# A change to a kernel

A Trainium2 kernel in Tile. Each change is traced through the code before it is run; then its result is given, and at the end why.

## The inputs

From the reference program:

~~~python
D_MODEL = 1024
BATCH = 1
SEQ = 256
DEPTH = 2
CHUNK = 64
Q_BLOCK = 128
NORM_EPS = 1e-6
NEG_INF = -1e30
N_EVEN = (DEPTH + 1) // 2
N_ODD = DEPTH // 2
RWKV_HEAD_DIM = 64
RWKV_WIDTH = D_MODEL // 2
RWKV_HEADS = RWKV_WIDTH // RWKV_HEAD_DIM
DECAY_LORA = 64
ICLR_LORA = 64
GATE_LORA = 160
RWKV_GN_EPS = 1e-5 * RWKV_HEAD_DIM
RWKV_SPLITS = (RWKV_WIDTH, 2 * RWKV_WIDTH, 3 * RWKV_WIDTH,
               3 * RWKV_WIDTH + DECAY_LORA, 3 * RWKV_WIDTH + DECAY_LORA + ICLR_LORA)
RWKV_COLS = 3 * RWKV_WIDTH + DECAY_LORA + ICLR_LORA + GATE_LORA
S5_WIDTH = D_MODEL - RWKV_WIDTH
S5_GROUP = 16
S5_GROUPS = S5_WIDTH // S5_GROUP
S5_STATE = 64
S5_DT_MIN = 1e-3
S5_DT_MAX = 1e-1
IN_COLS = RWKV_COLS + S5_WIDTH
MIX_WIDTH = RWKV_WIDTH + S5_WIDTH
DIFF_HEAD_DIM = 64
DIFF_V_DIM = 2 * DIFF_HEAD_DIM
DIFF_HEADS = D_MODEL // DIFF_V_DIM
DIFF_WIDTH = DIFF_HEADS * DIFF_V_DIM
MEM_LEN = 256
MEM_HEADS = 4
MEM_HEAD_DIM = D_MODEL // MEM_HEADS
D_FF = 2816
N_EXPERTS = 8
TOP_K = 2
def setup_inputs(seed=0):
    out = dict(first_inputs(seed))
    for name, value in second_inputs(seed + 1).items():
        if name != "x":
            out[name + "_2"] = value
    return out
def setup_inputs(seed=0):
    import zlib
    import numpy as np
    out = dict(_drawn_inputs(seed))
    spreads = {}
    factors = {'norm_xattn': 4.273,
     'norm_mem': 4.042,
     'xa_q_gain': 4.222,
     'xa_k_gain': 3.902,
     'rw_k_k': 8.0,
     's5_lam_re': 64.0,
     's5_b_glu': 2.932,
     'da_lam_q1': 4.105,
     'norm1_g_2': 5.443,
     'q_norm_g_2': 48.912,
     'k_norm_g_2': 44.296,
     'sg_norm_g_2': 64.0,
     'norm2_g_2': 21.605,
     'moe_b_router': 4.763,
     'sg_b_2': 8.0}
    for name, (base, spread) in spreads.items():
        noise = np.random.default_rng([zlib.crc32(name.encode()), seed]).standard_normal(out[name].shape)
        drawn = base * np.exp(spread * noise) if base else spread * noise
        out[name] = jnp.asarray(drawn.astype(out[name].dtype))
    for name, factor in factors.items():
        out[name] = (out[name] * factor).astype(out[name].dtype)
    return out
~~~

## The kernel

This version passes the check below. Parts that the changes do not touch are left out, as marked.

~~~python
import math
from contextlib import ExitStack
import numpy as np
import concourse.bass as bass
import concourse.tile as tile
from concourse import mybir
from concourse.masks import make_identity
F32 = mybir.dt.float32
F32R = mybir.dt.float32r
I32 = mybir.dt.int32
U32 = mybir.dt.uint32
AF = mybir.ActivationFunctionType
ALU = mybir.AluOpType
AX = mybir.AxisListType.X
# ... lines 15 to 29 left out
XI, XP = 8, ('A', None)
# ... lines 31 to 33 left out
NE = 6
NP = 2
# ... lines 36 to 59 left out
def layout(I, phases):
    A = {}
    cols, off = [], {}
    def col(name, v):
        v = np.asarray(v, np.float32).reshape(-1, 128).T
        off[name] = (sum(c.shape[1] for c in cols), v.shape[1])
        cols.append(v)
    def dup(v):
        return np.concatenate([v, v])
    A["x"] = tok(I["x"][0])
    A["mem"] = tok(I["mem"][0])
    for l in range(2):
        for n in ("norm_mix", "norm_xattn", "norm_mem", "norm_ffn"):
            col(n + str(l), I[n][l])
        for n in ("xa_q_gain", "xa_k_gain"):
            col(n + str(l), I[n][l])
# ... lines 76 to 84 left out
    zb = {"WA": w[:, 1536:1664], "G0": w[:, 1664:1792], "G1": np.concatenate([w[:, 1792:1824], pad], 1),
          "Z": np.zeros((1024, 128), np.float32)}
    mu = I["rw_mu"][0]
    mub = {"WA": mu[1536:1664], "G0": mu[1664:1792], "G1": np.concatenate([mu[1792:], pad[0]])}
# ... lines 89 to 92 left out
        zb["u" + str(i)] = w[:, 1824 + i * 128:1824 + i * 128 + 128]
    A["w_z"] = s_tiles([zb[n] for n in ZB])
    col("mu", np.concatenate([mub[n] for n in ZB if n in mub]))
    for n in ("w0", "a0", "k_k", "k_a", "ln_w", "ln_b"):
        col("rw_" + n, I["rw_" + n][0])
    col("rw_r_k", I["rw_r_k"][0].reshape(512))
    A["wau"] = np.concatenate([I["rw_w_up"][0], I["rw_a_up"][0]], 0)
    A["gu0"] = np.ascontiguousarray(I["rw_g_up"][0, :128])
    A["gu1"] = np.ascontiguousarray(I["rw_g_up"][0, 128:])
    sx, tx = np.arange(64)[:, None], np.arange(64)[None, :]
# ... lines 103 to 109 stand in the diff
    A["rwc"] = np.concatenate([a.astype(np.float32) for a in rwc], 1)
    def gpl(a):
        return np.ascontiguousarray(a.reshape(16, 2, 64).transpose(1, 2, 0)).reshape(128, 16)
    s5 = [gpl(I["s5_lam_re"][0]), gpl(I["s5_lam_im"][0]),
          gpl(np.repeat(I["s5_log_dt"][0][:, None], 64, 1))]
    A["s5l"] = np.concatenate(s5, 1)
    def bd(a):
        o = np.zeros((2, 64, 16, 2, 16), np.float32)
        for i in range(2):
            o[i, :, :, i] = a.reshape(16, 2, 64, 16)[:, i].transpose(1, 0, 2)
        return o.reshape(128, 512)
    A["s5b"] = np.concatenate([bd(I["s5_b_re"][0]), bd(I["s5_b_im"][0])], 1)
    A["s5c"] = np.concatenate([bd(I["s5_c_re"][0].transpose(0, 2, 1)), bd(I["s5_c_im"][0].transpose(0, 2, 1))], 1)
    col("s5_d", I["s5_d"][0])
    col("s5_b_glu", I["s5_b_glu"][0])
# ... lines 125 to 128 left out
    col("da_q_gain", dup(I["da_q_gain"][0]))
    col("da_k_gain", dup(I["da_k_gain"][0]))
    col("da_sub_gain", I["da_sub_gain"][0])
    for n in ("q1", "k1", "q2", "k2"):
        col("lam_" + n, np.concatenate([I["da_lam_" + n][0], np.zeros(64, np.float32)]))
    q, k = np.arange(256)[:, None], np.arange(256)[None, :]
    d = np.where(k // 64 <= q // 64, -np.abs(q - k), NEG).astype(np.float32)
    A["dist"] = np.ascontiguousarray(np.concatenate([d[:128, :128], d[128:]], 1))
# ... lines 137 to 140 left out
    cs = np.concatenate([np.cos(ar), np.cos(ar), np.cos(ac), np.cos(ac)], 1)
    sn = np.concatenate([-np.sin(ar), np.sin(ar), -np.sin(ac), np.sin(ac)], 1)
    A["rope"] = np.concatenate([tok(cs), tok(sn)], 2).astype(np.float32)
    def swap(v):
        return v.reshape(2, 2, 16)[:, ::-1].reshape(64)
    for l in range(2):
        col("norm1_" + str(l), I["norm1_g_2"][l])
        col("norm2_" + str(l), I["norm2_g_2"][l])
        col("sg_b" + str(l), I["sg_b_2"][l])
        for i in range(3):
            col("conv%d_%d" % (l, i), I["conv_w_2"][l, i])
            col("fconv%d_%d" % (l, i), I["ffn_conv_w_2"][l, i])
        qg, kg = I["q_norm_g_2"][l], I["k_norm_g_2"][l]
        A["rows%d" % l] = np.ascontiguousarray(np.broadcast_to(
            np.concatenate([qg, swap(qg), kg, swap(kg), I["sg_norm_g_2"][l]]), (128, 512)))
# ... lines 156 to 162 left out
    for e in range(8):
        g, u = m_tiles(I["moe_w_gate"][0, e]), m_tiles(I["moe_w_up"][0, e])
        d = d_tiles(I["moe_w_down"][0, e])
        mt.append(np.concatenate([np.stack([a.reshape(7, 2, 128, 2048) for a in (g, u, d)], 1).reshape(42, 128, 2048)]))
    A["w_moe"] = np.concatenate(mt)
# ... lines 168 to 170 left out
    A["cols"] = np.ascontiguousarray(np.concatenate(cols, 1))
# ... lines 172 to 174 left out
def build(tc, dram, off, out, phases):
    nc = tc.nc
    ctx = ExitStack()
    cp = ctx.enter_context(tc.tile_pool(name="cp", bufs=1))
    wp = None
# ... lines 180 to 183 left out
    ps_i, pace, rounds, ready, nxt, rq, raw_i = 0, None, 0, None, None, None, -1
    V, S, G, T = nc.vector, nc.scalar, nc.gpsimd, nc.tensor
    def psA(shape=(128, 512), tag=None):
        nonlocal ps_i
        ps_i += 1
        return pp.tile(list(shape), F32, tag=tag or "AD"[ps_i % 2], name="psA", bufs=2)
    def psB(shape=(128, 512)):
        return pp.tile(list(shape), F32, tag="B", name="psB", bufs=2)
    def psC(shape=(128, 512)):
        return pp.tile(list(shape), F32, tag="C", name="psC", bufs=2)
# ... lines 194 to 200 left out
    def col(name, i=0):
        o, n = off[name]
        return cols[:, o + i:o + i + 1]
# ... lines 204 to 206 left out
    ident = cp.tile([128, 128], F32, name="ident")
    make_identity(nc, ident)
    np_ = ctx.enter_context(tc.tile_pool(name="np", bufs=1, side="right", reuse_waits="tile"))
    def wt(name, i):
        nonlocal raw_i
# ... lines 212 to 216 left out
        for j in range(2):
            s = slice(j * 1024, j * 1024 + 1024)
# ... lines 219 to 223 left out
                raw = q.tile([128, rawc], F32, tag="raw", name="raw", bufs=b)
                nc.sync.dma_start(raw, src if rawc == 2048 else src[:, s])
            if rawc == 1024:
                r = slice(0, 1024)
            hi = wp.tile([128, 1024], F32R, tag="whi", name="whi", bufs=nw)
            lo = wp.tile([128, 1024], F32R, tag="wlo", name="wlo", bufs=nw)
            S.copy(hi, raw[:, r])
            V.tensor_tensor(lo, raw[:, r], hi.bitcast(F32), op=ALU.subtract)
            h2.append((hi, lo))
        def cut(o, n):
            hi, lo = h2[o // 1024]
            return hi[:, o % 1024:o % 1024 + n], lo[:, o % 1024:o % 1024 + n]
        return cut
    def drive(*gens, bg=iter(()), slow=iter(()), every=1):
        nonlocal rounds
        gens = list(gens)
        while gens:
# ... lines 241 to 248 left out
            if pace is None:
                next(bg, None)
            else:
                with tc.issue_after(pace.ins):
                    next(bg, None)
    def every(g, n):
        while True:
            for _ in range(n):
                next(g, None)
            yield
    def every_n(g, n):
        i = 0
        for _ in g:
# ... lines 262 to 264 left out
    def idle(n):
        for _ in range(n):
            yield
    def chain(*fns):
        for f in fns:
            yield from f
    def mm3(ps, ah, al, bh, bl, st, sp):
        T.matmul(ps, ah, bh, start=st, stop=False)
        T.matmul(ps, ah, bl, start=False, stop=False)
        T.matmul(ps, al, bh, start=False, stop=sp)
    def rsqrt(x, n, eng=None, pool=None):
# ... lines 276 to 280 left out
        V.tensor_scalar(t.bitcast(I32), x.bitcast(I32), 1, None, op0=ALU.logical_shift_right)
        V.tensor_scalar(y.bitcast(I32), t.bitcast(I32), -1.0, 1597463007.0, op0=ALU.mult, op1=ALU.add)
        V.tensor_scalar(xm, x, -0.5, None, op0=ALU.mult)
        for _ in range(3):
# ... lines 285 to 298 left out
        V.tensor_scalar(x2, x2, eps, None, op0=ALU.add)
# ... lines 300 to 303 left out
    def split(hi, lo, src, scale=None):
# ... lines 305 to 324 left out
    def norm_part(nm, x, n, t):
        hi, lo, ss, gain, tag = nm[:5]
        ts = slice(t * 128, t * 128 + 128)
        ps = psA((128, 4, 128), tag)
# ... lines 329 to 351 left out
    def norm_end(nm):
        hi, lo, ss, gain, tag = nm[:5]
# ... lines 354 to 376 left out
        ps = psC((128, 2, 128))
# ... lines 378 to 384 left out
        ps = [psA(tag=tag) for _ in range(2)]
# ... lines 386 to 435 left out
    def mem_kv(l, tag, st, xp=None):
        m = [wp.tile([128, 1024], F32, tag="raw", name="mem", bufs=nraw) for _ in range(2)] if rawc == 1024 else None
        if m is None:
            m2 = wp.tile([128, 2, 1024], F32, tag="raw", name="mem", bufs=nraw)
# ... lines 440 to 450 left out
        def heads_T(c, kn, ks):
            for t in range(2):
                for a in range(2):
                    s = slice(a * 256, a * 256 + 256)
                    V.tensor_scalar(kn[t][:, s], kn[t][:, s], ks[t][:, a:a + 1], None, op0=ALU.mult)
                pt = psC((128, 4, 128))
                for b in range(4):
                    T.transpose(pt[:, b], kn[t][:, b * 128:(b + 1) * 128], ident)
                for b in range(2):
                    S.activation(kT[:, 4 * c + b:4 * c + 4:2, t * 128:t * 128 + 128], pt[:, b::2], AF.Copy,
                                 scale=gk[:, b:b + 1])
# ... lines 462 to 486 left out
    def open_kv(l):
        mem_ctx[l] = ExitStack()
        mem_pools[l] = mem_ctx[l].enter_context(
            tc.tile_pool(name="kv%d" % l, bufs=1, side="right", reuse_waits="tile"))
# ... lines 491 to 507 left out
    def xattn(l):
# ... lines 509 to 512 left out
        def attn(c):
# ... lines 514 to 527 left out
            pT = ap.tile([128, 2, 2, 256], F32, tag="pT", name="pT", bufs=2)
# ... lines 529 to 554 left out
            for b2 in range(2):
                po = psA((128, 2, 256), XP[c]) if XP[c] else psB((128, 2, 256))
# ... lines 557 to 567 left out
    def diff_attn():
# ... lines 569 to 573 left out
        G.tensor_scalar(dr, dist, 1.0, None, op0=ALU.mult)
# ... lines 575 to 627 left out
        def attn(c):
            qT, kT, v = qkvs[c]
            po = [psA((128, 4, 128), "A") for _ in range(2)]
            for i2 in range(2):
                pts = [psC((128, 3, 128)) for _ in range(2)]
                for t in range(2):
                    n = 128 * (t + 1)
                    sc = [psB((128, 2, 256)) for _ in range(2)]
                    for x in range(2):
# ... lines 637 to 639 left out
                        for a in range(2):
                            g = slice(64 * a, 64 * a + 64)
                            pm = T.matmul(sc[a][:, x, :n], qT[g, i, t * 128:t * 128 + 128], kT[g, i, :n],
# ... lines 643 to 659 left out
                    for x in range(2):
                        for m in range(t + 1):
                            pm = T.transpose(pts[x][:, t + m], p[:, 0, x, m * 128:(m + 1) * 128], ident)
                    yield pm
                for x in range(2):
                    i = 2 * i2 + x
                    at = ap.tile([128, 3, 128], F32, tag="at", name="at", bufs=2)
# ... lines 667 to 670 left out
                    pm = T.matmul(po[1][:, i], at[:, 2], v[:, 1, hs], start=False, stop=True)
# ... lines 672 to 683 left out
            for t in range(2):
# ... lines 685 to 687 left out
                for i in range(4):
                    pm = T.transpose(pt[:, i], on[:, i], ident)
# ... lines 690 to 692 left out
        def paced(g):
            nonlocal pace
            for pm in g:
                pace = None
                yield
        tags, qkvs = [None], {}
        for _ in qkv(0):
            pass
        tags[0] = "D"
        pace = None
# ... lines 703 to 708 left out
        pace = None
        drive(paced(attn(1)), bg=every(kv, R1))
        drive(kv)
        pace = None
# ... lines 713 to 716 left out
        S.activation(o, ps, AF.Copy, scale=w[1])
# ... lines 718 to 720 left out
    def block2(l):
# ... lines 722 to 759 left out
        for b2 in range(2):
            pt = psC((128, 2, 2, 128))
            for a in range(2):
                for t in range(2):
                    b = 2 * b2 + a
                    T.transpose(pt[:, a, t], q[:, t, b * 128:(b + 1) * 128], ident)
            S.copy(qT[:, 2 * b2:2 * b2 + 2].rearrange("p a t -> p (a t)"), pt.rearrange("p a t c -> p (a t c)"))
        kr = ap.tile([128, 2, 128], F32, name="bkr")
# ... lines 768 to 770 left out
        for t in range(2):
            S.copy(kr[:, t], psk[t][:, :128])
            S.activation(v[:, t], psk[t][:, 128:256], AF.Copy, scale=rm[t])
            S.activation(su[:, t], psk[t][:, 256:], AF.Copy, scale=rm[t])
        r = head_norm([kr[:, t] for t in range(2)], rm, 2, 64)
        for t in range(2):
            rk = ap.tile([128, 2, 64], F32, tag="rk", name="rk", bufs=2)
            rotate(rk, kr[:, t], 1, t, 2)
            for g in range(2):
                S.activation(k[:, t, g], rk[:, g, None].to_broadcast([128, 2, 64]), AF.Copy, scale=r[t][:, g:g + 1])
        kT = ap.tile([128, 2, 256], F32, name="bkT")
        def attn():
            pt = psC((128, 2, 2, 128))
            for g in range(2):
                for t in range(2):
                    T.transpose(pt[:, g, t], k[:, t, g].rearrange("p d c -> p (d c)"), ident)
            S.copy(kT.rearrange("p g t -> p (g t)"), pt.rearrange("p g t c -> p (g t c)"))
            yield
            def soft(g, t):
                sc = [psB((128, 2, 256)) if t == 0 else psA((128, 2, 256), "D") for _ in range(2)]
                for b in range(2):
                    for x in range(2):
                        r = slice(64 * x, 64 * x + 64)
# ... lines 794 to 799 left out
                for x in range(2):
                    V.tensor_reduce(nm[:, x], sc[x], axis=AX, op=ALU.max, negate=True)
                    V.tensor_tensor(nb[:, x], nm[:, x], rr[:, x], op=ALU.mult)
                    for b in range(2):
                        S.activation(p[:, x, b], sc[x][:, b], AF.Exp, bias=nb[:, x, b:b + 1],
                                     scale=rr[:, x, b:b + 1], accum_out=sm[:, x, b:b + 1])
# ... lines 806 to 811 left out
            pTs = [ap.tile([128, 4, 2, 256], F32, tag="bpT", name="bpT", bufs=2) for _ in range(2)]
            def turn(g, t, p):
                for x in range(2):
                    pt = psC((128, 2, 2, 128))
                    for b in range(2):
                        for m in range(2):
                            T.transpose(pt[:, b, m], p[:, x, b, m * 128:(m + 1) * 128], ident)
                    V.tensor_copy(pTs[g][:, x::2, :, t * 128:(t + 1) * 128], pt)
                    yield
            def out(g):
                po = psB((128, 2, 256))
                for b in range(2):
                    for x in range(2):
                        for m in range(2):
                            T.matmul(po[64 * x:64 * x + 64, b], v[:, m, 64 * g:64 * g + 64], pTs[g][:, 2 * b + x, m],
                                     start=m == 0, stop=m == 1)
                s = slice(2 * g, 2 * g + 2)
                split(mh[:, s].rearrange("p a t -> p (a t)"), ml[:, s].rearrange("p a t -> p (a t)"),
                      po.rearrange("p a t -> p (a t)"))
            pend = []
            for u in [(g, t) for g in range(2) for t in range(2)] + [None, None]:
# ... lines 833 to 835 left out
                if len(pend) > 1 or not u and pend:
                    e = pend.pop(0)
                    yield from turn(*e)
# ... lines 839 to 841 left out
        def rest():
# ... lines 843 to 846 left out
            for t in range(2):
                S.copy(vr[:, t], pss[t][:, :256])
                S.activation(cb[:, t], pss[t][:, 256:], AF.Copy, scale=rm[t])
# ... lines 850 to 854 left out
            for t in range(2):
                S.activation(cx[:, t], psx[t][:, 256:], AF.Copy, scale=rm[t])
                V.scalar_tensor_tensor(cx[:, t], psx[t][:, :256], rm[t], cx[:, t], op0=ALU.mult, op1=ALU.mult)
            go = ap.tile([128, 2, 256], F32, name="bgo")
            pg = psC((128, 2, 4, 64))
# ... lines 860 to 862 left out
            for t in range(2):
                V.tensor_tensor(go[:, t].rearrange("p (a b) -> p a b", a=4), pg[:, t],
                                colr("sg_b%d" % l)[:, :, None].to_broadcast([128, 4, 64]), op=ALU.add)
                V.tensor_tensor(go[:, t], go[:, t], su[:, t], op=ALU.mult)
            yield
            pt = psC((128, 2, 2, 128))
            for b in range(2):
                for t in range(2):
                    T.transpose(pt[:, b, t], go[:, t, b * 128:(b + 1) * 128], ident)
# ... lines 872 to 874 left out
            for b in range(2):
                pt = psC((128, 2, 2, 128))
                for t in range(2):
                    T.transpose(pt[:, 0, t], cx[:, t, b * 128:(b + 1) * 128], ident)
                    T.transpose(pt[:, 1, t], cb[:, t, b * 128:(b + 1) * 128], ident)
# ... lines 880 to 887 left out
    def mix0():
        nonlocal junk_at
        with tc.tile_pool(name="z", bufs=1, reuse_waits="tile") as zp:
# ... lines 891 to 905 left out
            with tc.tile_pool(name="rw", bufs=1, reuse_waits="tile") as rp:
# ... lines 907 to 912 left out
                with tc.tile_pool(name="s5prep", bufs=1, reuse_waits="tile") as sp:
                    s5c = s5_prep(zp, sp)
                def s5():
                    zx.close()
                    sp = s5x.enter_context(tc.tile_pool(name="s5", bufs=1, side="right", reuse_waits="tile"))
                    yield from s5_table(sp, s5c)
                    yield from s5_main(sp, s5c, yab, uT)
                rwkv(rp, zpair, yab, uT, rrow, s5())
                s5x.close()
            with tc.tile_pool(name="mo", bufs=1, reuse_waits="tile") as sp:
# ... lines 923 to 930 left out
    def rwkv(rp, zpair, ya, uT, rrow, s5g):
        def load(name, n, rows=128):
            t = rp.tile([rows, n], F32, name=name)
            S.dma_start(t, dram(name))
            return t
        rwc = load("rwc", 962)
        wau, gu0, gu1 = load("wau", 512), load("gu0", 512), load("gu1", 512, 32)
        mAR, lm, eye = rwc[:, :128], rwc[:, 128:512], rwc[:, 512:576]
        smask, hsel, hblk = rwc[:, 576:832], rwc[:, 832:834], rwc[:, 834:962]
        om = rp.tile([128, 15], F32, name="om")
        V.tensor_scalar(om, colr("mu"), -1.0, 1.0, op0=ALU.mult, op1=ALU.add)
        oka = rp.tile([128, 4], F32, name="oka")
        V.tensor_scalar(oka, colr("rw_k_a"), -1.0, 1.0, op0=ALU.mult, op1=ALU.add)
        hw0 = rp.tile([128, 8], F32, name="hw0")
# ... lines 945 to 950 stand in the diff
            return lm[:, j * 64:(j + 1) * 64][:, None, :].to_broadcast([128, 4, 64])
        def e(name, shape=(128, 256)):
            return rp.tile(list(shape), F32, tag="e", name=name, bufs=NE)
        def t2(name, shape, n=2):
            return mp.tile(list(shape), F32, tag=name, name=name, bufs=n)
        def t3(name, shape, n=2):
            return rp.tile(list(shape), F32, tag=name, name=name, bufs=n)
        def shift(n, ps, o):
            i = blocks.index(n)
            zs = e("zs")
            V.tensor_tensor(zs, ps, rrow, op=ALU.mult)
            S.activation(o, zs, AF.Copy, scale=om[:, i:i + 1])
            V.scalar_tensor_tensor(o[:, 1:], zs[:, :255], col("mu", i), o[:, 1:], op0=ALU.mult, op1=ALU.add)
            return o
        z = {}
        def zgen():
            for i in range(len(ZB) // 2):
                for r in zpair(i):
                    if r is not None:
# ... lines 970 to 973 left out
                        else:
                            o = rp.tile([128, 256], F32, tag="z" + m[0], name="z" + m, bufs={"W": 1, "G": 2, "v": 4}.get(m[0], 3))
# ... lines 976 to 978 left out
                            elif m[0] == "G":
                                S.activation(o, o, AF.Tanh, scale=0.5)
                                G.tensor_scalar(o, o, 0.5, 0.5, op0=ALU.mult, op1=ALU.add)
                    yield
        zg = zgen()
        nonlocal junk_at
        junk_at = (rp, 256)
        kv = mem_kv(0, "D", rp)
        mctx = ExitStack()
        def need(n):
# ... lines 989 to 1009 stand in the diff
        st = {}
        def ew(p):
            wa = need("WA")
            k, r, v = need("k%d" % p), need("r%d" % p), need("v%d" % p)
            ps = slice(p * 128, p * 128 + 128)
            pw = psB((128, 256))
            T.matmul(pw, wau[:64, ps], wa[:64], start=True, stop=True)
            pa = psB((128, 256))
            T.matmul(pa, wau[64:, ps], wa[64:], start=True, stop=True)
            th = e("th")
            S.activation(th, pw, AF.Tanh, scale=0.5, bias=hw0[:, p:p + 1])
            G.tensor_scalar(th, th, 1.0, None, op0=ALU.add)
            kq, sq = e("kq"), e("sq")
            S.activation(sq, k, AF.Square, scale=col("rw_k_k", p))
            S.activation(kq, k, AF.Copy, scale=col("rw_k_k", p))
            a = e("a")
            S.activation(a, pa, AF.Tanh, scale=0.5, bias=hw0[:, 4 + p:5 + p])
            G.tensor_scalar(a, a, 0.5, 0.5, op0=ALU.mult, op1=ALU.add)
            pn = psC((128, 2, 2))
# ... lines 1029 to 1032 left out
            D = t3("D", (128, 4, 65), 4)
            G.memset(D[:, :, 0:1], 1.0)
            S.activation(D[:, :, 1:], ch(th), AF.Exp, scale=cdec)
            S.activation(th, th, AF.Exp, scale=-cdec)
            n2 = t3("n2", (128, 4))
            V.tensor_scalar(n2, pn.rearrange("p a b -> p (a b)"), 1e-24, None, op0=ALU.max)
            rn = rsqrt(n2, 4)
            yield from idle(EI)
            V.tensor_copy(sq.rearrange("p (a b) -> p a b", a=4), rn[:, :, None].to_broadcast([128, 4, 64]))
            pb = psC((128, 2, 128))
            for t in range(2):
# ... lines 1044 to 1052 stand in the diff
            t1 = e("t1")
            V.tensor_scalar(t1, a, col("rw_k_a", p), oka[:, p:p + 1], op0=ALU.mult, op1=ALU.add)
            V.tensor_tensor(t1, t1, k, op=ALU.mult)
            kt = t3("kt", (128, 256), NP)
            V.tensor_tensor(kt, t1, th, op=ALU.mult)
            yield
            V.scalar_tensor_tensor(t1, r, col("rw_r_k", p), t1, op0=ALU.mult, op1=ALU.mult)
            pv = psC((128, 256))
            T.matmul(pv, hblk, t1, start=True, stop=True)
            V.tensor_tensor(ya[:, p], pv, v, op=ALU.mult)
            st[p] = (D, KR, b, kt, v)
# ... lines 1064 to 1114 stand in the diff
                if j == 0:
                    VB = fill0()
                elif j == 1:
                    KT, X = fill1()
                elif j == 2:
                    fill2()
# ... lines 1121 to 1167 stand in the diff
            V.tensor_reduce(ms[:, 4:], cq, axis=AX, op=ALU.add)
# ... lines 1169 to 1179 stand in the diff
            ps = slice(p * 128, p * 128 + 128)
            T.matmul(pg, gu0[:, ps], z["G0"], start=True, stop=False)
            T.matmul(pg, gu1[:, ps], need("G1")[:32], start=False, stop=True)
            V.tensor_tensor(ya[:, p], ya[:, p], pg, op=ALU.mult)
            yield
        def slow():
            while "u3" not in z or len(z) < 19:
                yield
            yield from s5g
        def zrest():
            for _ in zg:
# ... lines 1191 to 1194 left out
        mp = mctx.enter_context(tc.tile_pool(name="mat", bufs=1, reuse_waits="tile"))
# ... lines 1196 to 1200 left out
    def gb(x, n=32):
        return x[:, :, None].to_broadcast([128, 16, n])
    def s5_prep(zp, sp):
# ... lines 1204 to 1231 left out
        V.scalar_tensor_tensor(dt, q, 1.0, s, op0=ALU.add, op1=ALU.mult)
# ... lines 1233 to 1237 left out
        V.scalar_tensor_tensor(rho, q, 1.0, s, op0=ALU.add, op1=ALU.mult)
# ... lines 1239 to 1245 left out
        c2 = 2029.0 / 2 ** 20
        c3 = 2 * math.pi - c1 - c2
        V.scalar_tensor_tensor(r, n, -c1, th, op0=ALU.mult, op1=ALU.add)
        V.scalar_tensor_tensor(r, n, -c2, r, op0=ALU.mult, op1=ALU.add)
# ... lines 1250 to 1277 left out
        tt(wi, w1, w2, ALU.subtract)
# ... lines 1279 to 1287 left out
        for i, (x, y, op) in enumerate(((wr, wi, ALU.subtract), (wi, wr, ALU.add))):
            G.tensor_tensor(e2[:, i], b3[:, 0], gb(x), op=ALU.mult)
            G.tensor_tensor(bt, b3[:, 1], gb(y), op=ALU.mult)
            G.tensor_tensor(e2[:, i], e2[:, i], bt, op=op)
        WB = zp.tile([128, 4, 2, 128], F32, name="WB")
        for j2 in range(2):
            pt = psC((128, 2, 2, 128))
            for a in range(2):
                for i in range(2):
                    j = 2 * j2 + a
                    T.transpose(pt[:, a, i], e2[:, i, 4 * j:4 * j + 4].rearrange("p g i -> p (g i)"), ident)
            S.copy(WB[:, 2 * j2:2 * j2 + 2], pt)
        pw = [(co, si)]
        for i in range(7):
# ... lines 1302 to 1305 left out
            tt(qc, m1, m2, ALU.subtract)
# ... lines 1307 to 1310 left out
    def s5_table(sp, q):
        ct = sp.tile([128, 16, 128], F32, name="ctab")
        sT = sp.tile([128, 16, 128], F32, name="stab")
        u1 = sp.tile([128, 16, 64], F32, tag="R", name="u1", bufs=NR)
        G.memset(ct[:, :, 0:1], 1.0)
        G.memset(sT[:, :, 0:1], 0.0)
        for i in range(7):
            n = 1 << i
            pc, ps = q["pw"][i]
            a, b = (slice(0, n), slice(n, 2 * n))
            for o, x, y, op in ((ct, pc, ps, ALU.subtract), (sT, ps, pc, ALU.add)):
                G.tensor_tensor(o[:, :, b], ct[:, :, a], gb(x, n), op=ALU.mult)
                G.tensor_tensor(u1[:, :, :n], sT[:, :, a], gb(y, n), op=ALU.mult)
                G.tensor_tensor(o[:, :, b], o[:, :, b], u1[:, :, :n], op=op)
        q["ct"], q["sT"] = ct, sT
        yield
    def s5_main(sp, q, yab, uT):
        ct, sT, rho, WB, cc = q["ct"], q["sT"], q["rho"], q["WB"], q["cc"]
        pc, ps = q["pw"][7]
        yT = yab[:, 4:]
        for j in range(4):
            py = psA((128, 256), "A")
            for x2 in range(2):
                gs = slice(4 * j + 2 * x2, 4 * j + 2 * x2 + 2)
                R = sp.tile([128, 2, 2, 2, 128], F32, tag="R", name="R", bufs=NR)
                for x in range(2):
# ... lines 1337 to 1344 left out
                    cb = ct[:, gp, None, None, :].to_broadcast([128, 2, 2, 128])
                    sb = sT[:, gp, None, None, :].to_broadcast([128, 2, 2, 128])
# ... lines 1347 to 1349 left out
                    G.tensor_tensor(R[:, x, 1], M[:, 1], N[:, 0], op=ALU.subtract)
# ... lines 1351 to 1353 left out
                for c in range(2):
                    for x in range(2):
                        gp = 4 * j + 2 * x2 + x
                        rb = rho[:, gp:gp + 1].to_broadcast([128, 128])
# ... lines 1358 to 1407 left out
    def moe():
# ... lines 1409 to 1413 left out
        G.tensor_scalar(tri, tri0, 1.0, None, op0=ALU.mult)
        G.memset(tri0, 1.0)
        ones = ap.tile([128, 128], F32R, name="ones")
        G.tensor_scalar(ones, tri0, 1.0, None, op0=ALU.mult)
        iota = ap.tile([128, 128], F32, name="iota")
        G.iota(iota, pattern=[[1, 128]], base=-1000, channel_multiplier=0, allow_small_or_imprecise_dtypes=True)
        iota8 = ap.tile([128, 8], F32, name="iota8")
        G.iota(iota8, pattern=[[1, 8]], base=0, channel_multiplier=0, allow_small_or_imprecise_dtypes=True)
# ... lines 1422 to 1459 left out
        def gather(cs, first=False):
# ... lines 1461 to 1479 left out
            ot = ap.tile([128, 2, 2, 128], F32R, tag="ohT", name="ohT", bufs=2)
# ... lines 1481 to 1492 left out
        def expert(base, xh, xl, ot, rs, x, g, scatter=None, mid=None, first=False):
# ... lines 1494 to 1502 left out
            for c in range(7):
# ... lines 1504 to 1523 left out
                hh = ap.tile([128, 4, 128], F32R, tag="mhh", name="mhh", bufs=2)
# ... lines 1525 to 1540 left out
        def pair(e2):
# ... lines 1542 to 1557 left out
    def ffn(l):
# ... lines 1559 to 1562 left out
        def t256(name, bufs=2):
# ... lines 1564 to 1572 left out
        for j in range(22):
# ... lines 1574 to 1594 left out
            hh = ap.tile([128, 256], F32R, tag="hh", name="hh", bufs=6)
# ... lines 1596 to 1602 left out
    for pi, ph in enumerate(phases):
        nxt = gains[phases[pi + 1]] if pi + 1 < len(phases) else None
        if BUFS.get(ph, WBUF) != (nraw, nw, rawc):
# ... lines 1606 to 1609 left out
            wp = wctx.enter_context(tc.tile_pool(name="wp", bufs=1, reuse_waits="tile"))
# ... lines 1611 to 1613 left out
        if ph == "ff1":
            rq, raw_i = (rqn, rqx.enter_context(
                tc.tile_pool(name="rq2", bufs=1, side="right", reuse_waits="tile"))), -1
        with tc.tile_pool(name=ph, bufs=1, reuse_waits="tile") as ap:
# ... lines 1618 to 1647 left out
    I = {k: np.asarray(v) for k, v in inputs.items()}
# ... lines 1649 to 1665 left out
~~~

## The check

Each version is built for the chip and then run in the instruction-level simulator with its race detector on. The run must end, and the outputs must be finite and agree with the reference within bounds. A version can fail by a data race, a semaphore race, a deadlock, NaN or inf, wrong values, a read of memory that it has not written, or a refusal by the build. The simulator fills memory that was never written with NaN and refuses most reads of bytes that still belong to an earlier tile. Tile gives a tile its slot at its first write; tiles of one tag take their slots in the order in which the code first writes them, while other ready work may be reordered; a deadlock over slots is found when the kernel is built. The race detector takes semaphore waits and drains, with what follows from them, as order. Queue order serves between TensorE's matmuls and transposes, except in the row-tile case below; on another engine it does not order a compute instruction's write after an earlier compute instruction's read, whatever the distance. It also counts as data races, when nothing orders them, two engines on one PSUM bank and 32-partition quadrant, reads included; two matmuls from different row tiles of one tiling mode into one bank and quadrant; and two Pool instructions in which different Q7 cores both read or both write the same 16 partitions, the cores being counted from each operand's start partition. A wait on an engine's compute instruction covers its earlier compute instructions. Most reads of SBUF or PSUM bytes last written under another tensor's name are refused, padding included.

## Change 1, to the kernel above

~~~diff
--- before.py
+++ after.py
@@ -103,7 +103,7 @@
     lm = [((sx >> j) % 2 == 0) & ((tx >> j) % 2 == 1) & (sx >> (j + 1) == tx >> (j + 1)) for j in range(6)]
     half = np.arange(128)[:, None] // 64
     rwc = [np.tile(np.concatenate([sx < tx, sx <= tx], 1), (2, 1)),
-           np.tile(np.concatenate([-1.0 * lm[0]] + [a.T for a in lm[1:]], 1), (2, 1)),
+           np.tile(np.concatenate([-1.0 * lm[0]] + [-1.0 * a.T for a in lm[1:]], 1), (2, 1)),
            np.tile(sx == tx, (2, 1)),
            np.broadcast_to(np.arange(256)[None] % 64 != 0, (128, 256)),
            half == np.arange(2)[None], half == half.T]
@@ -945,6 +945,8 @@
         V.tensor_scalar(hw0[:, :4], colr("rw_w0"), 0.5, None, op0=ALU.mult)
         V.tensor_scalar(hw0[:, 4:], colr("rw_a0"), 0.5, None, op0=ALU.mult)
         blocks = [n for n in ZB if n[0] not in "uZ"]
+        zero = rp.tile([128, 128], F32, name="zero")
+        G.memset(zero, 0.0)
         eyeb = eye[:, None, :].to_broadcast([128, 4, 64])
         mb = mAR[:, None, :].to_broadcast([128, 4, 128])
         def lmb(j):
@@ -989,21 +991,23 @@
             while n not in z:
                 next(zg)
             return z[n]
-        def heads(fn):
+        ROWQ = ((0, 0), (1, 1), (0, 1), (1, 0))
+        ROWH = ((0, 0), (1, 1), (1, 0), (0, 1))
+        QQ = ((0, 0), (0, 1), (1, 0), (1, 1))
+        half = (slice(0, 64), slice(64, 128))
+        def blocks_of(order, *fns):
             nonlocal pace
-            for c in range(4):
-                for hh in range(2):
-                    pace = fn(c, slice(64 * hh, 64 * hh + 64))
-        def heads_T(out, x, w=None, n=3):
+            for c2 in range(2):
+                for pair in (order[:2], order[2:]):
+                    for fn in fns:
+                        for hh, q in pair:
+                            pace = fn(2 * c2 + q, 2 * hh + c2, half[hh], half[q], hh, q, c2) or pace
+        def turn(out, x):
             nonlocal pace
-            lo, hi = slice(0, 64), slice(64, 128)
-            for c in range(4):
-                if c < n:
-                    T.transpose(out(c), w(c), eye[lo])
-                    pace = T.matmul(out(c)[hi], x(c, slice(0, 128)), ident[:, 64:], start=True, stop=True)
-                else:
-                    for g in (lo, hi):
-                        pace = T.matmul(out(c)[g], x(c, g), eye[g], start=True, stop=True)
+            for c2 in range(2):
+                pace = T.transpose(out(c2), x(c2), ident)
+        def two(c2):
+            return slice(2 * c2, 2 * c2 + 2)
         def ch(x):
             return x.rearrange("p (c t) -> p c t", c=4)
         cdec = -0.5 * math.exp(-0.5)
@@ -1044,9 +1048,9 @@
                 T.matmul(pb[:, t], sq[:, t * 128:(t + 1) * 128], ident, start=True, stop=True)
             yield
             V.tensor_tensor(kq, kq, pb.rearrange("p a b -> p (a b)"), op=ALU.mult)
-            KR = t3("KR", (128, 4, 2, 64), NP)
-            V.tensor_tensor(KR[:, :, 0], ch(kq), D[:, :, :64], op=ALU.mult)
-            V.tensor_tensor(KR[:, :, 1], ch(r), D[:, :, 1:], op=ALU.mult)
+            KR = t3("KR", (128, 2, 4, 64), NP)
+            V.tensor_tensor(KR[:, 0], ch(kq), D[:, :, :64], op=ALU.mult)
+            V.tensor_tensor(KR[:, 1], ch(r), D[:, :, 1:], op=ALU.mult)
             b = t3("b", (128, 256), NP)
             V.tensor_tensor(b, kq, a, op=ALU.mult)
             V.tensor_tensor(b, b, th, op=ALU.mult)
@@ -1064,51 +1068,47 @@
             yield
         def mat(p):
             D, KR, b, kt, v = st[p]
-            kr = KR.rearrange("p c a t -> p c (a t)")
-            p1 = psB((128, 4, 128))
-            heads(lambda c, g: T.matmul(p1[g, c], b[g, c * 64:c * 64 + 64], kr[g, c], start=True, stop=True))
-            AR = t2("AR", (128, 4, 128))
-            V.tensor_tensor(AR, p1, mb, op=ALU.mult)
+            W = t2("W", (128, 2, 2, 2, 128))
+            p1 = [psB((128, 2, 2, 128)) for _ in range(2)]
+            for k, x in ((0, b), (1, kt)):
+                blocks_of(ROWH, lambda c, i, f, g, hh, q, c2: T.matmul(
+                    p1[hh][g, k, c2], x[f, c * 64:c * 64 + 64], KR[f, :, c], start=True, stop=True))
+            for hh in range(2):
+                V.tensor_tensor(W[:, hh].rearrange("p k c t -> p (k c) t"), p1[hh].rearrange("p k c t -> p (k c) t"), mb, op=ALU.mult)
             TZ = t2("TZ", (128, 2, 4, 64), 4)
-            V.tensor_tensor(TZ[:, 1], AR[:, :, :64], lmb(0), op=ALU.mult)
+            V.tensor_tensor(TZ[:, 1].rearrange("p (h c) t -> p h c t", h=2), W[:, :, 0, :, :64],
+                            lm[:, None, None, :64].to_broadcast([128, 2, 2, 64]), op=ALU.mult)
             V.tensor_tensor(TZ[:, 1], TZ[:, 1], eyeb, op=ALU.add)
             yield
-            p2 = psB((128, 4, 128))
-            heads(lambda c, g: T.matmul(p2[g, c], kt[g, c * 64:c * 64 + 64], kr[g, c], start=True, stop=True))
-            BR = t2("BR", (128, 4, 128))
-            V.tensor_tensor(BR, p2, mb, op=ALU.mult)
             pt = psC((128, 4, 64))
-            heads_T(lambda c: pt[:, c], lambda c, g: TZ[g, 1, c],
-                    lambda c: TZ[:64, 1, c:c + 2].rearrange("p a t -> p (a t)"))
+            blocks_of(QQ, lambda c, i, f, g, hh, q, c2: T.matmul(pt[g, i], TZ[g, 1, i], eye[g], start=True, stop=True))
             S.copy(TZ[:, 0], pt)
             yield
+            def wide(ps, k):
+                return lambda c2: ps[:, k, c2::2]
             def fill0():
-                VB = t2("VB", (128, 4, 2, 64))
-                px = psB((128, 4, 2, 64))
-                heads_T(lambda c: px[:, c, 0], lambda c, g: v[g, c * 64:c * 64 + 64],
-                    lambda c: v[:64, c * 64:c * 64 + 128])
-                heads_T(lambda c: px[:, c, 1], lambda c, g: b[g, c * 64:c * 64 + 64],
-                    lambda c: b[:64, c * 64:c * 64 + 128])
+                VB = t2("VB", (128, 2, 4, 64))
+                px = psB((128, 2, 4, 64))
+                turn(wide(px, 0), lambda c2: v[:, c2 * 128:c2 * 128 + 128])
+                turn(wide(px, 1), lambda c2: b[:, c2 * 128:c2 * 128 + 128])
                 S.copy(VB, px)
                 return VB
             def fill1():
                 KT = t2("KT", (128, 4, 64))
                 X = t2("X", (128, 4, 2, 64))
-                py = psB((128, 4, 2, 64))
-                heads_T(lambda c: py[:, c, 0], lambda c, g: kt[g, c * 64:c * 64 + 64],
-                    lambda c: kt[:64, c * 64:c * 64 + 128])
-                heads_T(lambda c: py[:, c, 1], lambda c, g: KR[g, c, 0],
-                    lambda c: kr[:64, c], 4)
-                S.copy(KT, py[:, :, 0])
-                S.copy(X[:, :, 0], py[:, :, 1])
+                py = psB((128, 2, 4, 64))
+                turn(wide(py, 0), lambda c2: kt[:, c2 * 128:c2 * 128 + 128])
+                turn(wide(py, 1), lambda c2: KR[:, 0, two(c2)].rearrange("p a b -> p (a b)"))
+                S.copy(KT, py[:, 0])
+                S.copy(X[:, :, 0], py[:, 1])
                 return KT, X
             def fill2():
                 pz = psB((128, 4, 64))
-                heads(lambda c, g: T.matmul(pz[g, c], BR[g, c, :64], VB[g, c, 0], start=True, stop=True))
+                blocks_of(QQ, lambda c, i, f, g, hh, q, c2: T.matmul(pz[g, i], W[g, hh, 1, c2, :64], VB[g, 0, i], start=True, stop=True))
                 S.copy(X[:, :, 1], pz)
             for j in range(5):
                 pY = psC((128, 4, 64))
-                heads(lambda c, g: T.matmul(pY[g, c], AR[g, c, :64], TZ[g, 0, c], start=True, stop=True))
+                blocks_of(QQ, lambda c, i, f, g, hh, q, c2: T.matmul(pY[g, i], W[g, hh, 0, c2, :64], TZ[g, 0, i], start=True, stop=True))
                 Y = t2("Y", (128, 4, 64))
                 V.tensor_tensor(Y, pY, lmb(j + 1), op=ALU.mult)
                 yield
@@ -1121,47 +1121,57 @@
                 pT = psC((128, 2, 4, 64))
                 lo = 1 if j == 4 else 0
                 if not lo:
-                    heads(lambda c, g: T.matmul(pT[g, 0, c], TZ[g, 1, c], Y[g, c], start=True, stop=True))
-                heads(lambda c, g: T.matmul(pT[g, 1, c], Y[g, c], TZ[g, 1, c], start=True, stop=True))
+                    blocks_of(QQ, lambda c, i, f, g, hh, q, c2: T.matmul(pT[g, 0, i], eye[g], TZ[g, 0, i], start=True, stop=False),
+                              lambda c, i, f, g, hh, q, c2: T.matmul(pT[g, 0, i], TZ[g, 1, i], Y[g, i], start=False, stop=True))
+                blocks_of(QQ, lambda c, i, f, g, hh, q, c2: T.matmul(pT[g, 1, i], eye[g], TZ[g, 1, i], start=True, stop=False),
+                          lambda c, i, f, g, hh, q, c2: T.matmul(pT[g, 1, i], Y[g, i], TZ[g, 1, i], start=False, stop=True))
                 TN = t2("TZ", (128, 2, 4, 64), 4)
-                V.tensor_tensor(TN[:, lo:], TZ[:, lo:], pT[:, lo:], op=ALU.subtract)
+                S.copy(TN[:, lo:], pT[:, lo:])
                 TZ = TN
                 yield
             PQ = t2("PQ", (128, 4, 2, 64))
             pq = psB((128, 4, 128))
-            heads(lambda c, g: T.matmul(pq[g, c], TZ[g, 1, c], X[g, c].rearrange("p a t -> p (a t)"), start=True, stop=True))
+            blocks_of(QQ, lambda c, i, f, g, hh, q, c2: T.matmul(pq[g, i], TZ[g, 1, i], X[g, i].rearrange("p a t -> p (a t)"),
+                                                      start=True, stop=True))
             S.mul(PQ.rearrange("p c a t -> p (c a t)"), pq.rearrange("p c t -> p (c t)"), -1.0)
             yield
             MT = t2("MT", (128, 4, 64))
             HT = t2("HT", (128, 4, 64))
-            pm = psC((128, 4, 2, 64))
-            heads(lambda c, g: T.matmul(pm[g, c, 0], PQ[g, c, 0], VB[g, c, 1], start=True, stop=True))
-            heads(lambda c, g: T.matmul(pm[g, c, 1], PQ[g, c, 0], AR[g, c, 64:], start=True, stop=True))
-            V.tensor_tensor(MT, pm[:, :, 0], eyeb, op=ALU.add)
-            V.tensor_tensor(HT, pm[:, :, 1], KR[:, :, 1], op=ALU.add)
-            yield
             ST = t2("ST", (128, 4, 64))
-            for c in range(3):
-                pS = psC((128, 4, 64))[:, 0]
-                for hh in range(2):
-                    g = slice(64 * hh, 64 * hh + 64)
-                    T.matmul(pS[g], KT[g, c], VB[g, c, 0], start=True, stop=False)
-                    T.matmul(pS[g], VB[g, c, 1], PQ[g, c, 1], start=False, stop=c == 0)
-                    if c:
-                        T.matmul(pS[g], MT[g, c], ST[g, c], start=False, stop=True)
-                V.tensor_scalar(ST[:, c + 1], pS, D[:, c, 64:65], None, op0=ALU.mult)
+            pm = [psC((128, 3, 2, 64)) for _ in range(2)]
+            blocks_of(ROWQ, lambda c, i, f, g, hh, q, c2: T.matmul(pm[q][f, 0, c2], eye[g], eye[g], start=True, stop=False),
+                      lambda c, i, f, g, hh, q, c2: T.matmul(pm[q][f, 0, c2], PQ[g, i, 0], VB[g, 1, i], start=False, stop=True))
+            blocks_of(ROWQ, lambda c, i, f, g, hh, q, c2: T.matmul(pm[q][f, 1, c2], PQ[g, i, 0], W[g, hh, 0, c2, 64:], start=True, stop=True))
+            blocks_of(ROWQ, lambda c, i, f, g, hh, q, c2: T.matmul(pm[q][f, 2, c2], KT[g, i], VB[g, 0, i], start=True, stop=False),
+                      lambda c, i, f, g, hh, q, c2: T.matmul(pm[q][f, 2, c2], VB[g, 1, i], PQ[g, i, 1], start=False, stop=True))
+            for q in range(2):
+                S.copy(MT[:, q::2], pm[q][:, 0])
+                V.tensor_tensor(ST[:, q + 1:4:2], pm[q][:, 2, :2 - q], D[:, q:3:2, 64:65].to_broadcast([128, 2 - q, 64]), op=ALU.mult)
+                V.tensor_tensor(HT[:, q::2], pm[q][:, 1], KR[:, 1, q::2], op=ALU.add)
+            yield
+            for c in range(1, 3):
+                pS = psC((128, 64))
+                for f in half:
+                    T.matmul(pS[f], MT[f, c], ST[f, c], start=True, stop=True)
+                V.scalar_tensor_tensor(ST[:, c + 1], pS, D[:, c, 64:65], ST[:, c + 1], op0=ALU.mult, op1=ALU.add)
                 yield
-            po = psB((128, 4, 64))
-            def omm(c, g):
-                T.matmul(po[g, c], AR[g, c, 64:], PQ[g, c, 1], start=True, stop=False)
-                m = T.matmul(po[g, c], BR[g, c, 64:], VB[g, c, 0], start=False, stop=c == 0)
-                return T.matmul(po[g, c], HT[g, c], ST[g, c], start=False, stop=True) if c else m
-            heads(omm)
+            po = [psB((128, 2, 2, 64)) for _ in range(2)]
+            for r in range(2):
+                T.matmul(po[r][half[1 - r], 1 - r], zero[half[r], :64], zero[half[r]], start=True, stop=True)
+            T.matmul(po[1][:64, 1, 0], zero[64:, :64], zero[64:, :64], start=True, stop=True)
+            blocks_of(QQ, lambda c, i, f, g, hh, q, c2: T.matmul(po[q][g, hh, c2], W[g, hh, 0, c2, 64:], PQ[g, i, 1], start=True, stop=False),
+                      lambda c, i, f, g, hh, q, c2: T.matmul(po[q][g, hh, c2], W[g, hh, 1, c2, 64:], VB[g, 0, i], start=False, stop=q != hh or c == 0),
+                      lambda c, i, f, g, hh, q, c2: T.matmul(po[q][g, hh, c2], HT[f, c], ST[f, c], start=False, stop=True) if q == hh and c else None)
+            blocks_of(ROWH, lambda c, i, f, g, hh, q, c2: T.matmul(po[hh][g, hh, c2], HT[f, c], ST[f, c], start=True, stop=True) if q != hh and c else None)
+            ot = t2("MT", (128, 2, 2, 64))
+            S.copy(ot, po[0].rearrange("p h c v -> p c h v"))
+            V.tensor_tensor(ot, ot, po[1].rearrange("p h c v -> p c h v"), op=ALU.add)
+            ot = ot.rearrange("p c h v -> p (c h) v")
             ms = t2("ms", (128, 8))
-            V.tensor_reduce(ms[:, :4], po, axis=AX, op=ALU.add)
+            V.tensor_reduce(ms[:, :4], ot, axis=AX, op=ALU.add)
             V.tensor_scalar(ms[:, :4], ms[:, :4], 1.0 / 64, None, op0=ALU.mult)
             ct = t2("ct", (128, 4, 64))
-            V.tensor_tensor(ct, po, ms[:, :4, None].to_broadcast([128, 4, 64]), op=ALU.subtract)
+            V.tensor_tensor(ct, ot, ms[:, :4, None].to_broadcast([128, 4, 64]), op=ALU.subtract)
             yield
             cq = e("cq", (128, 4, 64))
             S.activation(cq, ct, AF.Square)
@@ -1169,11 +1179,10 @@
             rs = rms_of(ms[:, 4:], 4, 64, 64e-5)
             V.tensor_tensor(ct, ct, rs[:, :, None].to_broadcast([128, 4, 64]), op=ALU.mult)
             yield
-            pf = psC((128, 4, 64))
-            heads_T(lambda c: pf[:, c], lambda c, g: ct[g, c],
-                    lambda c: ct[:64, c:c + 2].rearrange("p a t -> p (a t)"))
+            pf = psC((128, 256))
+            turn(lambda c2: pf[:, c2 * 128:c2 * 128 + 128], lambda c2: ct[:, two(c2)].rearrange("p a b -> p (a b)"))
             ln = e("ln")
-            S.activation(ln, pf.rearrange("p c t -> p (c t)"), AF.Identity, scale=col("rw_ln_w", p), bias=col("rw_ln_b", p))
+            S.activation(ln, pf, AF.Identity, scale=col("rw_ln_w", p), bias=col("rw_ln_b", p))
             V.tensor_tensor(ya[:, p], ya[:, p], ln, op=ALU.add)
             yield
             pg = psC((128, 256))
~~~

### Trace

1. The hunks in order.
- `layout`: masks 1 to 5 of `lm` are negated; the width of `rwc` stays 962.
- `zero`: a new [128,128] F32 tile in `rp`, 512 bytes per partition, set by `G.memset`.
- Helpers: `heads` and `heads_T` give way to `blocks_of`, `turn`, `two`, `ROWQ`, `ROWH`, `QQ` and `half`.
- `ew`: `KR` becomes (128,2,4,64).
- `mat`, first part: `W` replaces `AR` and `BR`; two psB tiles `p1`; `VB` becomes (128,2,4,64); the fills use full transposes.
- Doubling loop: the old `TZ` is added in PSUM through `eye`; `S.copy` replaces the subtraction.
- State and output: two psC tiles `pm`, a changed `ST` recurrence, two psB tiles `po` with zero matmuls, `ot` under tag "MT", and `pf` filled by `turn`.

2. Sign of the masks. `lmb(0)` was already -1. The loop uses `lmb(j + 1)`, j=0..4, so masks 1..5, all now -1. Before, TN = TZ - pT with positive Y. Now `pT` receives eye·TZ plus TZ1ᵀY with negative Y. At j=4, `lo` is 1: `pT[:, 1:]` is written and `TN[:, 1:]` copied, and afterwards only `TZ[g, 1, i]` is read. The values match.

3. Index map of `blocks_of`. It passes c=2*c2+q, i=2*hh+c2, f=half[hh], g=half[q]. First trip with `ROWH`: (hh,q)=(0,0), c2=0 gives c=0, i=0. Middle trip (1,0), c2=0: c=0, i=2, f upper, g lower. Last trip (0,1), c2=1: c=3, i=1. Chunk parity therefore sits on partitions and head on the free index. All 8 (head, chunk) pairs are covered once, with the orders `ROWH`, `ROWQ` and `QQ` alike.

4. `p1[hh][g, k, c2]` from `x[f, ...]` and `KR[f, :, c]`. Could two row tiles meet in one bank? Row tile is hh and bank is `p1[hh]`, 512 floats, exactly 2 KiB. Row tile 0 only enters `p1[0]`, so crossing column halves is safe. Stationary start f and output start g are 0 or 64. The moving operand is (64,2,64) and the output (64,128): 128 columns each way, s by (a t), as the mask `mb` expects. Whether the builder compares shapes beyond the count, the Trainium skill does not say; this stays a small residual risk, shared by `wide` outputs and the zero matmuls.

5. `W[:, hh]` is written by V over all (k c). `TZ[:, 1]` viewed as h,c takes `W[:, :, 0, :, :64]`, (128,2,2,64), with the index 2h+c = i. `TZ[:, 0]` comes from `pt[g, i]`, row tile q into quadrants of q: diagonal, no crossing.

6. `turn(wide(px, 0), v...)`: input [(hh,d), (q,t)] for chunk pair c2, K=128. Output rows are (q,t), columns (hh,d), placed at `c2::2`, indices c2 and c2+2, which is 2*hh+c2. For c2=1: 1 and 3. Correct for v, b, kt, and `KR[:, 0, two(c2)]`, which merges contiguously. `S.copy(VB, px)` agrees in shape. `py[:, 0]` and `py[:, 1]` are fully written before the two copies. `fill2` reads `W[g, hh, 1, c2, :64]` and `VB[g, 0, i]`, both row tile q into `pz[g]`.

7. Accumulation in `pT`. Does one start wipe another's open group? A `QQ` pair is q=0, q=1 at one hh: start in lower, start in upper, then add in lower, add in upper. The PSUM page of the Trainium skill states that the start clears a bank by quadrants written. Lower and upper halves are distinct quadrants, so one group is open per bank and quadrant; each later start finds the earlier one closed. No bits are lost.

8. `pm`: shape (128,3,2,64) is 1536 bytes, one bank each. Output `pm[q][f, ...]`, operands on g=half[q]: row tile q, bank q. A `ROWQ` pair (0,0),(1,1) opens pm[0] lower and pm[1] upper, then closes both; (0,1),(1,0) opens pm[1] lower and pm[0] upper. Again one open group per bank and quadrant, and no row tile crosses into the other bank. S reads `pm[q][:, 0]` and V the same bank: Tile serializes same-bank accesses of two engines.

9. The recurrence. For q=0, `ST[:, 1:4:2]` is {1,3}, D indices {0,2}, pm `:2`. For q=1, `ST[:, 2:4:2]` is {2}, D {1}, pm `:1`. Then c=1: ST[2] = (MT[1]ᵀST[1])·D[1] + ST[2]; c=2 makes ST[3] likewise. The old code scaled the whole sum by D, so this is the same value. ST[0] is unwritten, yet every ST read has c nonzero. `pS[f]` comes from row tile f: diagonal. The in-place `ST[:, c + 1]` has identical input and output patterns.

10. `po`, coverage and row tiles. Zero matmuls: r=0 reads `zero[0:64]` and writes po[0] upper, hh=1, both c2; r=1 reads `zero[64:]` and writes po[1] lower, hh=0; the third writes po[1] lower, hh=1, c2=0, from upper rows. The `QQ` pass writes po[q] on half q, all hh and c2, by row tile q. Its third function applies when q==hh, so f=g. The `ROWH` pass writes `po[hh][g, hh, c2]` when q != hh: po[0] upper hh=0 with c=1,3, and po[1] lower hh=1 with c=2; c=0 is the hole already zeroed. Every byte of both tiles is written, and row tile r never leaves bank r. The late starts clear bits only in off-diagonal quadrants, where nothing is open, and not data, so the zeros remain.

11. The stop flag: `q != hh or c == 0` on the second function, then the third stops. `fn(...) or pace` keeps the last instruction when a lambda gives None, so `pace.ins` remains usable.

12. `ot` = po[0] + po[1], permuted to (c2, hh, v). V reads one PSUM input and SBUF `ot`. (q=0,hh=1): W terms in po[0], HT·ST in po[1]. (q=0,hh=0): all in po[0], zero in po[1]. `ct[:, two(c2)]` in the merged (c h) order is the two heads of one c2, and `turn` returns (hh,v) rows and (q,t) columns at c2*128. That matches `ln`.

13. Slots. `ot` under "MT" with bufs=2: this mat's `MT` was last read in the c=2 step, before `ot` is written. With two mats in step, MT(a), MT(b), ot(a), ot(b) each follow a released slot. psB pairs `p1` and `po` are read within the step that opens them, except `po`: it is read by `ot` before the next yield as well. Does another generator hold a psB or psC across a yield? The matching lines of `s5_main` and `mem_kv` are left out; the printed ones show none for B or C.

14. Space: W is 4 KiB, AR plus BR were 4 KiB; VB and KR keep their size; `zero` adds 512 bytes. The total cannot be formed. `zero` is written by Pool under its own name before the matmuls, a dependency Tile tracks.

15. Weighing: no certain fault was found. The riskiest new access is the off-diagonal output into shared quadrants, closed by `po[hh][g, hh, c2]` together with `HT[f, c]`, bank and row tile both hh. The residual risks are slot pressure from two-tile psB and psC sets, the mixed-shape operands and 512 bytes more SBUF. The forecast is a pass.

Verdict before the run: it passes the check (chance of passing: 80 in 100).

### Result

The version passed the check. It also gave the right result on a Trainium2 chip.

## Why change 1 passed

A near version deadlocked:

~~~text
DeadlockException: Deadlock detected!
Tile KR_1504 (needed by I-1506, InstTensorTensor from kernel.py::1049) is waiting for a slot of tag 'KR' (without tag= or offset=, a tile's tag is its name) of pool 'rw' (bufs=2); all of that tag's slots are held by KR_785, KR_797.
Tile TZ_1405 (needed by I-1406, InstTensorTensor from kernel.py::1122) is waiting for a slot of tag 'TZ' (without tag= or offset=, a tile's tag is its name) of pool 'mat' (bufs=2); all of that tag's slots are held by TZ_1252, TZ_928.
[cut]
~~~

From that version to this one (the hunks that bear on the fault; 6 others are left out):

~~~diff
--- before.py
+++ after.py
@@ -1064,27 +1068,28 @@
             yield
         def mat(p):
-            nonlocal pace
             D, KR, b, kt, v = st[p]
-            p1 = psB((128, 4, 128))
-            blocks_of(ROWH, lambda c, i, f, g: T.matmul(p1[g, i], b[f, c * 64:c * 64 + 64], KR[f, :, c], start=True, stop=True))
-            AR = t2("AR", (128, 4, 128))
-            V.tensor_tensor(AR, p1, mb, op=ALU.mult)
-            TZ = t2("TZ", (128, 2, 4, 64))
-            V.tensor_tensor(TZ[:, 1], AR[:, :, :64], lmb(0), op=ALU.mult)
+            W = t2("W", (128, 2, 2, 2, 128))
+            p1 = [psB((128, 2, 2, 128)) for _ in range(2)]
+            for k, x in ((0, b), (1, kt)):
+                blocks_of(ROWH, lambda c, i, f, g, hh, q, c2: T.matmul(
+                    p1[hh][g, k, c2], x[f, c * 64:c * 64 + 64], KR[f, :, c], start=True, stop=True))
+            for hh in range(2):
+                V.tensor_tensor(W[:, hh].rearrange("p k c t -> p (k c) t"), p1[hh].rearrange("p k c t -> p (k c) t"), mb, op=ALU.mult)
+            TZ = t2("TZ", (128, 2, 4, 64), 4)
+            V.tensor_tensor(TZ[:, 1].rearrange("p (h c) t -> p h c t", h=2), W[:, :, 0, :, :64],
+                            lm[:, None, None, :64].to_broadcast([128, 2, 2, 64]), op=ALU.mult)
             V.tensor_tensor(TZ[:, 1], TZ[:, 1], eyeb, op=ALU.add)
             yield
-            p2 = psB((128, 4, 128))
-            blocks_of(ROWH, lambda c, i, f, g: T.matmul(p2[g, i], kt[f, c * 64:c * 64 + 64], KR[f, :, c], start=True, stop=True))
-            BR = t2("BR", (128, 4, 128))
-            V.tensor_tensor(BR, p2, mb, op=ALU.mult)
             pt = psC((128, 4, 64))
-            blocks_of(QQ, lambda c, i, f, g: T.matmul(pt[g, i], TZ[g, 1, i], eye[g], start=True, stop=True))
+            blocks_of(QQ, lambda c, i, f, g, hh, q, c2: T.matmul(pt[g, i], TZ[g, 1, i], eye[g], start=True, stop=True))
             S.copy(TZ[:, 0], pt)
             yield
+            def wide(ps, k):
+                return lambda c2: ps[:, k, c2::2]
             def fill0():
                 VB = t2("VB", (128, 2, 4, 64))
                 px = psB((128, 2, 4, 64))
-                turn(lambda c2: px[:, 0, two(c2)].rearrange("p a b -> p (a b)"), lambda c2: v[:, c2 * 128:c2 * 128 + 128])
-                turn(lambda c2: px[:, 1, two(c2)].rearrange("p a b -> p (a b)"), lambda c2: b[:, c2 * 128:c2 * 128 + 128])
+                turn(wide(px, 0), lambda c2: v[:, c2 * 128:c2 * 128 + 128])
+                turn(wide(px, 1), lambda c2: b[:, c2 * 128:c2 * 128 + 128])
                 S.copy(VB, px)
                 return VB
@@ -1117,13 +1122,15 @@
                 lo = 1 if j == 4 else 0
                 if not lo:
-                    blocks_of(QQ, lambda c, i, f, g: T.matmul(pT[g, 0, i], TZ[g, 1, i], Y[g, i], start=True, stop=True))
-                blocks_of(QQ, lambda c, i, f, g: T.matmul(pT[g, 1, i], Y[g, i], TZ[g, 1, i], start=True, stop=True))
-                TN = t2("TZ", (128, 2, 4, 64))
-                V.tensor_tensor(TN[:, lo:], TZ[:, lo:], pT[:, lo:], op=ALU.subtract)
+                    blocks_of(QQ, lambda c, i, f, g, hh, q, c2: T.matmul(pT[g, 0, i], eye[g], TZ[g, 0, i], start=True, stop=False),
+                              lambda c, i, f, g, hh, q, c2: T.matmul(pT[g, 0, i], TZ[g, 1, i], Y[g, i], start=False, stop=True))
+                blocks_of(QQ, lambda c, i, f, g, hh, q, c2: T.matmul(pT[g, 1, i], eye[g], TZ[g, 1, i], start=True, stop=False),
+                          lambda c, i, f, g, hh, q, c2: T.matmul(pT[g, 1, i], Y[g, i], TZ[g, 1, i], start=False, stop=True))
+                TN = t2("TZ", (128, 2, 4, 64), 4)
+                S.copy(TN[:, lo:], pT[:, lo:])
                 TZ = TN
                 yield
             PQ = t2("PQ", (128, 4, 2, 64))
             pq = psB((128, 4, 128))
-            blocks_of(QQ, lambda c, i, f, g: T.matmul(pq[g, i], TZ[g, 1, i], X[g, i].rearrange("p a t -> p (a t)"),
+            blocks_of(QQ, lambda c, i, f, g, hh, q, c2: T.matmul(pq[g, i], TZ[g, 1, i], X[g, i].rearrange("p a t -> p (a t)"),
                                                       start=True, stop=True))
             S.mul(PQ.rearrange("p c a t -> p (c a t)"), pq.rearrange("p c t -> p (c t)"), -1.0)
~~~

The easiest place to break was the doubling loop's slots. In the near version, `V.tensor_tensor(TN[:, lo:], TZ[:, lo:], pT[:, lo:], op=ALU.subtract)` reads the old `TZ` while it first writes `TN`, so one `mat` needs two "TZ" slots at that instruction. Its tag had two slots (`t2`'s default n=2). The message shows TZ_1405 waiting for that subtraction with both slots held by TZ_1252 and TZ_928. Likely these belong to two `mat` generators in flight, each holding one and needing a second. KR_1504 likely waits as a consequence, since unfinished `mat`s still read KR_785 and KR_797.

The passing version writes `t2("TZ", (128, 2, 4, 64), 4)` at both places: two generators at two tiles each fit. It also moves the addition into PSUM with `eye[g]`. `S.copy(TN[:, lo:], pT[:, lo:])` then reads only `pT`, so the old tile's last readers are matmuls issued before `TN` is written. Whether the addition in PSUM alone would suffice was not run. The slot rule comes from the stated check: a slot is taken at the first write, and such a deadlock is found at build.

The other sharp risk, row tiles sharing a bank, is closed because `p1[hh]`, `pm[q]` and `po` are indexed by the row tile that writes them.

The trace in hindsight. The forecast was right. Steps 4, 8 and 10 decided it: row tile equals bank index for `p1`, `pm` and `po`, and every byte of `po` is written. Step 13 looked at slots but never counted tag "TZ", where the near version failed: two tiles per `mat`, two `mat`s, four slots. Step 13 is also false in "are read within the step that opens them, except `po`": `po` is allocated, filled and read into `ot` with no yield between, so there is no exception. Step 13 is false too where it says that the printed lines show no psB or psC tile held across a yield: `ew` fills `pb`, a psC tile, yields, and only then reads it in `V.tensor_tensor(kq, kq, pb.rearrange("p a b -> p (a b)"), op=ALU.mult)`, and `attn` of `diff_attn`, in another phase, holds `pts` across `yield pm`. For `s5_main` and `mem_kv` the step rested on left-out lines. The pass settles step 4's doubt about mixed-shape operands and step 14's about space.

To carry over. When a loop replaces a tile by a new one of the same tag, and the first write of the new one also reads the old, count two slots for each generator in flight and compare with `bufs`.
